# A change to a kernel

A Trainium2 kernel in raw Bass for eight cores. Each change is traced through the code before it is run; then its result is given, and at the end why.

## The inputs

From the reference program:

~~~python
D_MODEL = 1024
BATCH = 8
SEQ = 2048
DEPTH = 4
CTX_LEN = 256
GRID_W = 64
HEAD_DIM = 64
N_Q_HEADS = 8
N_KV_HEADS = 2
Q_PER_KV = N_Q_HEADS // N_KV_HEADS
ATTN_WIDTH = N_Q_HEADS * HEAD_DIM
KV_WIDTH = N_KV_HEADS * HEAD_DIM
POOL_WINDOWS = (2, 4, 8, 16)
N_POOL_GROUPS = len(POOL_WINDOWS)
POOL_WIDTH = D_MODEL - ATTN_WIDTH
POOL_GROUP_DIM = POOL_WIDTH // N_POOL_GROUPS
IN_WIDTH = ATTN_WIDTH + 2 * KV_WIDTH + POOL_WIDTH
MIX_WIDTH = ATTN_WIDTH + POOL_WIDTH
WINDOW = 128
Q_BLOCK = 128
ROPE_BASE = 10000.0
ROPE_FREQS = HEAD_DIM // 4
D_FF_DENSE = 2816
N_EXPERTS = 8
TOP_K = 2
D_FF_EXPERT = 3584
N_DENSE = (DEPTH + 1) // 2
N_MOE = DEPTH // 2
ALPHA = (2 * DEPTH) ** 0.25
BETA = (8 * DEPTH) ** -0.25
LN_EPS = 1e-6
NEG_INF = -1e30
kernel_name = "hybrid_pool_window_gqa_moe_dit"
def setup_inputs(seed: int = 0) -> dict:
    key = jax.random.key(seed)
    ks = jax.random.split(key, 24)
    nrm = jax.random.normal
    f32 = jnp.float32
    d = D_MODEL
    return {
        "x": nrm(ks[0], (BATCH, SEQ, d), f32),
        "c": nrm(ks[1], (BATCH, d), f32),
        "ctx": nrm(ks[2], (BATCH, CTX_LEN, d), f32),
        "c_ctx": nrm(ks[3], (d,), f32),
        "w_ada": nrm(ks[4], (DEPTH, d, 6 * d), f32) * (0.5 * d ** -0.5),
        "b_ada": nrm(ks[5], (DEPTH, 6 * d), f32) * 0.02,
        "w_in": nrm(ks[6], (DEPTH, d, IN_WIDTH), f32) * d ** -0.5,
        "w_pool": nrm(ks[7], (DEPTH, N_POOL_GROUPS, POOL_GROUP_DIM, POOL_GROUP_DIM), f32) * POOL_GROUP_DIM ** -0.5,
        "pool_scale": 1.0 + 0.02 * nrm(ks[8], (DEPTH, POOL_WIDTH), f32),
        "sink": 0.5 * nrm(ks[9], (DEPTH, N_Q_HEADS), f32),
        "w_out": nrm(ks[10], (DEPTH, MIX_WIDTH, d), f32) * (BETA * MIX_WIDTH ** -0.5),
        "ln_g": 1.0 + 0.02 * nrm(ks[11], (DEPTH, 2, d), f32),
        "ln_b": 0.02 * nrm(ks[12], (DEPTH, 2, d), f32),
        "dense_w1": nrm(ks[13], (N_DENSE, d, D_FF_DENSE), f32) * d ** -0.5,
        "dense_w3": nrm(ks[14], (N_DENSE, d, D_FF_DENSE), f32) * d ** -0.5,
        "dense_w2": nrm(ks[15], (N_DENSE, D_FF_DENSE, d), f32) * (BETA * D_FF_DENSE ** -0.5),
        "router": nrm(ks[16], (N_MOE, d, N_EXPERTS), f32) * d ** -0.5,
        "moe_w1": nrm(ks[17], (N_MOE, N_EXPERTS, d, D_FF_EXPERT), f32) * d ** -0.5,
        "moe_w3": nrm(ks[18], (N_MOE, N_EXPERTS, d, D_FF_EXPERT), f32) * d ** -0.5,
        "moe_w2": nrm(ks[19], (N_MOE, N_EXPERTS, D_FF_EXPERT, d), f32) * (BETA * D_FF_EXPERT ** -0.5),
    }
~~~

## The kernel

This version passes the check below. Parts that the changes do not touch are left out, as marked.

~~~python
import numpy as np
import ml_dtypes
from contextlib import ExitStack
from itertools import chain
import concourse.bass as bass
import concourse.mybir as mybir
from concourse.bass_utils import run_bass_kernel_spmd
F32 = mybir.dt.float32
BF16 = mybir.dt.bfloat16
I32 = mybir.dt.int32
U32 = mybir.dt.uint32
AF = mybir.ActivationFunctionType
ALU = mybir.AluOpType
AX = mybir.AxisListType
D = 1024
KC = 8
NLAT = 2048
NCTX = 256
T = NLAT + NCTX
DEPTH = 4
TGS = [(0, 512), (512, 512), (1024, 512), (1536, 512), (2048, 256)]
NTILE = T // 128
POOL_WINDOWS = (2, 4, 8, 16)
FC_DENSE = 22
FC_MOE = 28
NEXP = 8
ALPHA = (2 * DEPTH) ** 0.25
LN_EPS = 1e-6
# ... lines 29 to 35 stand in the diff
NRW = 6
NRX = 10
BASE = 16512
SBUF_END = 229344
STOP = None
FULLFILL = False
class Tok:
    __slots__ = ("key", "sem", "val", "clock")
    def __init__(self, key, sem, val, clock):
        self.key, self.sem, self.val, self.clock = key, sem, val, clock
class DSem:
    __slots__ = ("key", "sem", "cnt")
    def __init__(self, key, sem):
        self.key, self.sem, self.cnt = key, sem, 0
class Reg:
    __slots__ = ("name", "w", "r", "ds")
    def __init__(self, name, ds=None):
        self.name, self.w, self.r, self.ds = name, None, {}, ds
# ... lines 54 to 57 left out
def _emit(E, item, v=None):
    waits, fns, sem, inc = item
# ... lines 60 to 63 left out
    if isinstance(fns, dict):
        fns = fns[v]
    if callable(fns):
        fns = [fns]
# ... lines 68 to 70 left out
    if sem is not None:
        ins.then_inc(sem, inc)
class Sched:
# ... lines 74 to 80 left out
    def dsem(self, name):
        if name not in self.dsems:
            self.dsems[name] = DSem("d_" + name, self.es.enter_context(
                self.nc.semaphore("dsem_%s%s" % (self.tag, name))))
        return self.dsems[name]
    def _deps(self, E, R, W, skip=None):
# ... lines 87 to 101 left out
    def _waits(self, E, deps):
        out = {}
        for t in sorted(deps, key=lambda t: -t.val):
            if E.seen.get(t.key, 0) >= t.val:
                continue
            out[t.key] = (t.sem, t.val)
# ... lines 108 to 117 left out
    def op(self, en, fns, R=(), W=()):
        E = self.eng[en]
        waits = self._waits(E, self._deps(E, R, W))
        E.cnt += 1
        self._push(E, (waits, fns, E.sem, 1))
        clock = dict(E.seen)
        clock[E.name] = E.cnt
        t = Tok(E.name, E.sem, E.cnt, clock)
        for r in R:
            r.r[E.name] = t
        for w in W:
            w.w = t
            w.r = {}
        return t
    def raw(self, en, fns, R=()):
        E = self.eng[en]
        waits = self._waits(E, self._deps(E, R, ()))
        self._push(E, (waits, fns, None, 0))
    def dma(self, qn, fn, R=(), W=(), ds=None, batch=False):
        E = self.eng[qn]
        ds = ds if ds is not None else W[0].ds
        waits = self._waits(E, self._deps(E, R, W, ds.key if batch else None))
        ds.cnt += 16
        self._push(E, (waits, fn, ds.sem, 16))
        t = Tok(ds.key, ds.sem, ds.cnt, dict(E.seen))
        for r in R:
            r.r[t.key] = t
        for w in W:
            w.w = t
            w.r = {}
        return t
# ... lines 149 to 152 left out
    def all_seen(self):
        full = {E.name: E.cnt for E in self.eng.values()}
        full.update({d.key: d.cnt for d in self.dsems.values()})
        return full
class Buf:
    __slots__ = ("ap", "reg")
    def __init__(self, ap, reg):
        self.ap, self.reg = ap, reg
class Ring:
    def __init__(self, bufs):
        self.bufs, self.i = bufs, 0
    def next(self):
        b = self.bufs[self.i % len(self.bufs)]
        self.i += 1
        return b
# ... lines 168 to 170 left out
    def reg(self, lo, hi, name, ds=None):
# ... lines 172 to 192 left out
def MM(out, lhsT, rhs, st=True, sp=True):
    return lambda h: h.matmul(out, lhsT, rhs, start=st, stop=sp)
def TR(out, in_, ident):
    return lambda h: h.transpose(out, in_, ident)
def ACTF(out, in_, func, **kw):
    return lambda h: h.activation(out=out, in_=in_, func=func, **kw)
def TT(out, a, b, op):
    return lambda h: h.tensor_tensor(out=out, in0=a, in1=b, op=op)
def TS(out, a, s1, s2, op0, op1=None):
    if op1 is None:
        return lambda h: h.tensor_scalar(out=out, in0=a, scalar1=s1, scalar2=None, op0=op0)
    return lambda h: h.tensor_scalar(out=out, in0=a, scalar1=s1, scalar2=s2, op0=op0, op1=op1)
def STT(out, a, s, b, op0, op1):
    return lambda h: h.scalar_tensor_tensor(out=out, in0=a, scalar=s, in1=b, op0=op0, op1=op1)
def RED(out, in_, op, axis=None):
    return lambda h: h.tensor_reduce(out=out, in_=in_, axis=(axis or AX.X), op=op)
def RECIP(out, in_):
    return lambda h: h.reciprocal(out=out, in_=in_)
def COPY(out, in_):
    return lambda h: h.tensor_copy(out=out, in_=in_)
def MEMSET(ap, v):
    return lambda h: h.memset(ap, v)
# ... lines 215 to 218 left out
def DMA(out, in_, **kw):
    return lambda h: h.dma_start(out=out, in_=in_, **kw)
def run(gen):
    for _ in gen:
        pass
class Bufs:
    def __init__(self, items):
        self.free = [(0.0, n, b) for n, b in enumerate(items)]
        self.n = len(items)
class Ev:
    def __init__(self):
        self.t = None
def OP(*need):
    return ("op", need)
def ANY(*need):
    return ("any", need)
def GET(pool):
    return ("get", pool)
def WAIT(ev):
    return ("ev", ev)
def LAT(t):
    return ("lat", t)
SQRT, SILU = 0.301, 0.501
TABLE_OF = {SQRT: "sqrt", SILU: "silu"}
class Flow:
# ... lines 244 to 248 left out
    def put(self, pool, item):
        pool.free.append((self.t, pool.n, item))
        pool.n += 1
    def set(self, ev):
        ev.t = self.t
# ... lines 254 to 259 left out
    def run(self, gens):
        t0 = min(self.at["pe"], self.at["dve"])
        live = [[n, g, t0, None] for n, g in enumerate(gens)]
        for T in live:
            self._step(T, None)
        while live:
# ... lines 266 to 303 left out
            assert best is not None, "tasks wait for one another"
# ... lines 305 to 316 left out
def build():
# ... lines 318 to 320 left out
        return nc.dram_tensor(name, list(shape), dt, kind="ExternalInput").ap()
    def dscr(name, shape, dt=F32):
        return nc.dram_tensor(name, list(shape), dt, kind="Internal").ap()
    xin = din("xin", [T, D])
    cc_d = din("cc", [128, KC, 2])
    bada_d = din("bada", [2, DEPTH, 6 * D])
# ... lines 327 to 338 left out
    w_ada = din("w_adaT", [DEPTH, 12, 2, 128, 4 * 512])
# ... lines 340 to 350 left out
    MODD = dscr("MODD", [DEPTH, 6, 2, D])
    S = Sched(nc, es, "")
    AR = Arena()
# ... lines 354 to 359 left out
    def buf(name, shape, dt, off, dsn=None, ar=AR, sch=None):
        t, size = place(name, shape, dt, off)
        ds = (sch or S).dsem(dsn) if dsn else None
        r = ar.reg(off, off + size, name, ds) if ar is not None else Reg(name, ds)
        return Buf(t[:], r)
    def ring(name, n, shape, dt, off, dsn=None, ar=AR, sch=None):
        size = int(np.prod(shape[1:])) * (4 if dt in (F32, I32, U32) else 2)
        return Ring([buf(name, shape, dt, off + i * size, (dsn + str(i)) if dsn else None, ar, sch)
                     for i in range(n)])
    cpos = [0]
    def const(name, shape, dt):
        t, size = place(name, shape, dt, cpos[0])
        cpos[0] += (size + 31) // 32 * 32
        assert cpos[0] <= 10240
        return t[:]
    constR = Reg("const", S.dsem("const"))
    IDB = const("idb", [128, 128], BF16)
    IDF = const("idf", [128, 128], F32)
    MASK = const("mask", [128, 384], BF16)
    TRI = const("tri", [128, 256], BF16)
    EDGE = const("edge", [128, 64], F32)
    RC = const("rc", [128, 32], F32)
    PSC = const("psc", [128, DEPTH * 4], F32)
    SK = const("sk", [128, DEPTH * 8], F32)
    ROUT = const("rout", [128, 2 * KC * NEXP], F32)
    CC = const("cc", [128, KC, 2], F32)
    CCB = const("ccb", [128, KC, 2], BF16)
    MODC = const("modc", [128, DEPTH, 64], F32)
# ... lines 388 to 394 left out
    PT_ = const("ptmp", [128, 2, 6, NEXP], F32)
    DSTF = const("dstf", [128, 6, 2], F32)
    DST = [const("dst%d" % i, [128, 1], U32) for i in range(2 * NTILE)]
    GW = const("gw", [128, NTILE, 2], F32)
    CNT = const("cnt", [128, NEXP], F32)
    NIF = const("nif", [128, 2, NEXP, 4], F32)
# ... lines 401 to 406 stand in the diff
    ccR, lgR, m8R, rtR, dstR, gwR, cntR, niR = [Reg(n) for n in ("cc", "lg", "m8", "rt", "dst", "gw", "cnt", "ni")]
    modcR = [Reg("modc%d" % i) for i in range(DEPTH)]
    moddR = [[Reg("modd%d_%d" % (i, w)) for w in range(6)] for i in range(DEPTH)]
    bstR = Ring([Buf(BST[:, i], Reg("bst%d" % i)) for i in range(4)])
    SM = Ring([Buf(SMT[:, i], Reg("sm%d" % i)) for i in range(8)])
    HdR = [Reg("Hd%d" % i) for i in range(NTILE)]
    O_VEC, O_A, O_Z, O_HL, O_XN, O_DYN = 10240, 26624, 63488, 79872, 96256, 102400
    O_RW, O_TMP = 181248, 205824
    VEC = [buf("vec%d" % i, [128, D], F32, O_VEC + i * 4096, "vec%d" % i) for i in range(4)]
    At, _ = place("A", [128, KC, T], BF16, O_A)
    At = At[:]
    Ar = [[AR.reg(O_A + k * T * 2 + i * 256, O_A + k * T * 2 + (i + 1) * 256, "A%d_%d" % (k, i))
           for i in range(NTILE)] for k in range(KC)]
    def new_A_regs():
        for k in range(KC):
            for i in range(NTILE):
                lo = O_A + k * T * 2 + i * 256
                Ar[k][i] = AR.reg(lo, lo + 256, "A%d_%d" % (k, i))
    def a_regs(ks, t0, n):
        return [Ar[k][i] for k in ks for i in range(t0 // 128, (t0 + n) // 128)]
# ... lines 427 to 430 left out
    PSB = es.enter_context(nc.psum_tensor("PSB", [128, 4096], F32))
    BK = [Buf(PSB[:, i * 512:(i + 1) * 512], Reg("bk%d" % i)) for i in range(8)]
    PR = Ring(BK[:6])
    PR8 = Ring(BK)
    TRB = (BK[6], BK[7])
    first = True
    for dst, src in ((CC, cc_d), (IDB, idb_d), (IDF, idf_d), (MASK, mask_d), (TRI, tri_d), (EDGE, edge_d),
                     (RC, rc_d), (PSC, psc_d), (SK, sink_d), (ROUT, rout_d)):
# ... lines 439 to 444 stand in the diff
                buf("bad", [128, 512], F32, O_TMP + 4096, "bad"))
    def ada_load(B, l, c):
        wb = B[0].next()
        for hf in range(2):
            S.dma("pool", DMA(wb.ap[:, hf * 4:(hf + 1) * 4, :].rearrange("p k n -> p (k n)"), w_ada[l, c, hf]),
                  W=[wb.reg], batch=True)
        return wb
    def ada_step(B, l, c, wb, PR):
        which, half = c // 2, c % 2
        bad = B[2]
        S.dma("sp", DMA(bad.ap[0:2, :], bada_d[:, l, c * 512:(c + 1) * 512]), W=[bad.reg])
        pb = PR.next()
        S.op("pe", [MM(pb.ap[0:2, :], CCB[:, k, :], wb.ap[:, k, :], k == 0, k == KC - 1) for k in range(KC)],
             R=[wb.reg, ccR], W=[pb.reg])
        rw = B[1].next()
        if which in (1, 4):
# ... lines 461 to 464 left out
        if which in (0, 1, 3, 4):
            wi = (0, 1, 3, 4).index(which)
# ... lines 467 to 477 left out
    def ada_gen(items, pr):
        B = ada_bufs()
        loads = []
        n = len(items)
        for j in range(min(3, n)):
            loads.append(ada_load(B, *items[j]))
        for j in range(n):
            ada_step(B, items[j][0], items[j][1], loads[j], pr)
            if j + 3 < n:
                loads.append(ada_load(B, *items[j + 3]))
            yield
# ... lines 489 to 492 left out
        last = (l == DEPTH - 1 and sub == 1)
        which = 2 if sub == 0 else 5
# ... lines 495 to 503 left out
    F = Flow()
# ... lines 505 to 508 left out
        for hf in range(2):
# ... lines 510 to 519 left out
    class Bnd:
        def __init__(self, l, sub, src, nxt, P, route=None, start=None):
# ... lines 522 to 644 left out
        def route_tile(self, i, s, z, zp, mv):
# ... lines 646 to 678 left out
            F.put(P["XF"], xf)
            yield OP(("dve", 0.2))
            S.op("dve", COPY(LG[:, i, :], lb.ap[:, 0:NEXP]), R=[lb.reg], W=[lgR])
            F.put(P["LG"], lb)
            rt["xb"][i] = xb
            F.set(self.done[i])
# ... lines 685 to 691 stand in the diff
        src = zt.ap.unsqueeze(1).to_broadcast([128, 3, D])
        for e in range(NEXP):
# ... lines 694 to 700 stand in the diff
        toks = [old.w] if old.w is not None else []
        for k, t in old.r.items():
            toks.extend(t if k == "*" else [t])
        base.r["*"] = toks
        new.r["*"] = []
        XY[which] = new
# ... lines 707 to 719 left out
        P = z_rings()
# ... lines 721 to 744 left out
        for kk in range(2):
# ... lines 746 to 758 left out
        for kk in range(2):
# ... lines 760 to 806 left out
        items, E.cap = E.cap, outer
# ... lines 808 to 822 left out
    def moe_prefetch(S_, l, n_ar):
        RW = ring("rw", NRW, [128, 2, KC, 128], BF16, O_RW, "rw", n_ar, S_)
# ... lines 825 to 830 left out
    def moe_pass(S_, p, l, XdR, n_ar, pre=None):
# ... lines 832 to 836 left out
        E, ESP = S_.eng["pe"], S_.eng["sp"]
# ... lines 838 to 840 left out
        aet, _ = place("ae", [128, KC, CAP], BF16, 137216)
# ... lines 842 to 845 left out
        AEr = [Reg("ae%d" % g, S_.dsem("ae%d" % g)) for g in range(3)]
# ... lines 847 to 850 left out
        G = [mk("g", [128, CAP], BF16, o) for o in goff]
# ... lines 852 to 986 left out
        st = {"l": l, "i": l // 2, "W2": [], "n13": 3 * FC_DENSE}
# ... lines 988 to 1018 left out
        for ev in need:
# ... lines 1020 to 1024 left out
        wb = st["wb"][j]
        t0 = g * 768 + sub * 384
# ... lines 1027 to 1046 left out
        for hf in range(2):
# ... lines 1048 to 1052 left out
        for ev in evs:
# ... lines 1054 to 1058 left out
    def mixer_weights(l, st=None):
        st = {} if st is None else st
# ... lines 1061 to 1065 left out
        return st
    def mixer_alloc(st):
        l = st["l"]
        for j in range(12, 17):
            st["W"].append(buf("win", [128, KC, 128], BF16, 102400 + (j - 12) * 2048, "wuv"))
            S.dma("pool", DMA(st["W"][j].ap.rearrange("p k n -> p (k n)"), w_inx[l, j]), W=[st["W"][j].reg], batch=True)
# ... lines 1072 to 1078 stand in the diff
        st["TMP"] = Bufs([(tm[0], tm[1])])
    def in_proj_tasks(st, P, ready):
        l = st["l"]
        last = (l == DEPTH - 1)
        out = []
        for g in range(len(TGS)):
            t0, n = TGS[g]
# ... lines 1086 to 1091 left out
        return out
    def in_proj_unit(st, P, g, c, need):
        for ev in need:
            yield WAIT(ev)
        yield WAIT(st["ready"])
        t0, n = TGS[g]
# ... lines 1098 to 1104 stand in the diff
                    for k in range(KC)], R=st["wqkR"] + ar, W=[pa.reg])
        if g == 4:
            yield OP(("act", 0.4))
            S.op("act", ACTF(dst.ap, pa.ap[:, :n], AF.Copy, scale=qs), R=[pa.reg], W=[dst.reg])
            F.put(P["G1"], (pa, pb))
            return
# ... lines 1111 to 1121 left out
    def v_unit(st, P, i, need):
        for ev in need:
            yield WAIT(ev)
        yield WAIT(st["ready"])
        pb, p2 = yield GET(P["G1"])
        yield OP(("pe", 0.5))
# ... lines 1128 to 1311 stand in the diff
        for j in range(4):
            S.dma("pool", DMA(st["WO"][j].ap, w_out[l, j * 256:(j + 1) * 256, :].rearrange("(a p) n -> p a n", p=128)),
                  W=[st["WO"][j].reg], batch=True)
    def out_proj(st, i, bs):
        for hf in range(2):
            S.op("pe", [MM(bs[hf].ap, At[:, k, i * 128:(i + 1) * 128],
# ... lines 1318 to 1324 left out
    run(ada_gen([(0, c) for c in range(4)], PR))
    rest = [(0, c) for c in range(4, 12)] + [(1, c) for c in range(12)]
    mx = mixer_weights(0)
# ... lines 1328 to 1330 left out
    P = psum_pools(z_rings(), 0, 2, 2)
    bnd = Bnd(0, 0, None, (0, 0), P)
    tiles = bnd.tasks(range(NTILE))
    F.run(tiles + in_proj_tasks(mx, P, bnd.done))
    for l in range(DEPTH):
        last = (l == DEPTH - 1)
        moe = l % 2 == 1
# ... lines 1338 to 1355 stand in the diff
        op = ("psum", lambda i, bs, mx=mx: out_proj(mx, i, bs), 3.6, lambda i: [])
        if not moe:
            P = psum_pools(z_rings(), 0, 3, 1)
            P["OP"] = P["G1"]
            ff = dense_begin(l)
            b0 = Bnd(l, 0, op, (l, 1), P)
            t0 = b0.tasks(range(nt))
            free, vec, fin = Ev(), Ev(), Ev()
# ... lines 1364 to 1368 left out
            tasks = list(t0)
# ... lines 1370 to 1385 left out
            mx = nx
        else:
# ... lines 1388 to 1390 left out
            tasks = b0.tasks(range(nt))
# ... lines 1392 to 1395 left out
                before = after
            F.run(tasks)
            route_end(rt)
            YdR = moe_pass(S, 0, l, rt["XdR"], AR, pre)
            overflow(l, rt["XdR"])
            VEC[:] = [buf("vec%d" % j, [128, D], F32, O_VEC + j * 4096, "vec%d" % j) for j in range(4)]
# ... lines 1402 to 1409 stand in the diff
                    dst = DST[2 * i + kk]
                    S.dma("pool", lambda h, b=b, dst=dst: h.indirect_dma_start(
                        out=b.ap, out_offset=None, in_=Yd, in_offset=bass.IndirectOffsetOnAxis(dst, 0)),
                        R=[YdR, dstR], W=[b.reg])
                return y2
            if not last:
                mx = mixer_weights(l + 1)
# ... lines 1417 to 1420 left out
                tiles = bnd.tasks(range(nt))
# ... lines 1422 to 1425 left out
    for d in S.dsems.values():
        if d.key.startswith("d_z"):
            S.eng["sp"].h.wait_ge(d.sem, d.cnt)
# ... lines 1429 to 1431 left out
def _host_consts():
# ... lines 1433 to 1437 left out
    for p in range(128):
        d = p % 64
        blk = d // 16
        pos = row if blk < 2 else col
        ang = pos * freqs[d % 16]
        tabs[p, 0] = np.cos(ang)
        tabs[p, 1] = np.sin(ang) * (-1.0 if blk % 2 == 0 else 1.0)
# ... lines 1445 to 1452 stand in the diff
        for tt in range(hw):
            edge[:, gi, 0, tt] = 1.0 / (tt + hw)
        for ii in range(hw - 1):
            edge[:, gi, 1, ii] = 1.0 / (w - 1 - ii)
    tri = np.zeros((128, 256), np.float32)
    tri[:, 0:128] = (qi < j).astype(np.float32)
# ... lines 1459 to 1464 left out
    return dict(
        tabs=tabs,
        mask=mask.astype(ml_dtypes.bfloat16),
# ... lines 1468 to 1471 left out
        edge=edge.reshape(128, 64),
# ... lines 1473 to 1482 left out
    for kvg in range(2):
# ... lines 1484 to 1488 left out
    c_ = np.ascontiguousarray
# ... lines 1490 to 1500 left out
    wi = f(inp["w_in"])[:, :, _win_cols()].reshape(DEPTH, KC, 128, 17, 128)
# ... lines 1502 to 1526 left out
~~~

## The check

Each version is built for the chip and then run in the instruction-level simulator with its race detector on. The run must end, and the outputs must be finite and agree with the reference within bounds. A version can fail by a data race, a semaphore race, a deadlock, NaN or inf, wrong values, a read of memory that it has not written, or a refusal by the build. The simulator fills memory that was never written with NaN and refuses most reads of bytes that still belong to an earlier tile.

## Change 1, to the kernel above

~~~diff
--- before.py
+++ after.py
@@ -29,7 +29,7 @@
 LP = 2336
 ULAT = 8
 UCTX = 2072
-MASKNEG = -240000.0
+MASKBIG = 240000.0
 CAP = 1152
 REGION = 2 * CAP
 EGROUPS = [(0, 384), (384, 512), (896, 256)]
@@ -401,6 +401,7 @@
     NI = const("ni", [128, 2, NEXP, 4], I32)
     FLF = const("flf", [128, 2], F32)
     FLI = const("fli", [128, 2], I32)
+    NEG1 = const("neg1", [128, 128], F32)
     BST = const("bst", [128, 4, 12], F32)
     MV = const("mv", [128, 8, 4], F32)
     SMT = const("small", [128, 8, 4], F32)
@@ -439,6 +440,8 @@
         S.dma("sp", DMA(dst, src), W=[constR], batch=True)
     for b in BK:
         S.op("dve", MEMSET(b.ap, 0.0), W=[b.reg])
+    neg1R = Reg("neg1")
+    S.op("pool", MEMSET(NEG1, -1.0), W=[neg1R])
     S.op("act", ACTF(CCB, CC, AF.Silu), R=[constR], W=[ccR])
     def ada_bufs():
         return (ring("wa", 3, [128, KC, 512], BF16, O_RW, "wa"), ring("rows", 2, [128, 512], F32, O_TMP, "rows"),
@@ -685,7 +688,7 @@
     XY = {"x": Reg("Xd"), "y": Reg("Yd")}
     def fill_rows(which):
         dt = BF16 if which == "x" else F32
-        zt = buf("zero", [128, D], dt, O_XN, "zero")
+        zt = buf("zero", [128, D], dt, 102400, "zero")
         S.op("pool", MEMSET(zt.ap, 0.0), W=[zt.reg])
         lo, hi = (0, CAP if not FULLFILL else REGION) if which == "x" else (0, REGION)
         dst = Xd if which == "x" else Yd
@@ -694,7 +697,8 @@
             for r in range(e * REGION + lo, e * REGION + hi, 384):
                 S.dma("sp", DMA(dst[r:r + 384, :].rearrange("(j p) d -> p j d", p=128), src),
                       R=[zt.reg], W=[XY[which]], ds=zt.reg.ds, batch=True)
-                yield
+                yield LAT(5.0)
+                yield OP(("sp", 0.1))
     def epoch(which, name):
         old = XY[which]
         base, new = Reg(name + "b"), Reg(name)
@@ -1072,7 +1076,10 @@
         st["wuvR"] = [w.reg for w in st["W"][12:]]
         st["Q"] = [[buf("Q", [128, n], BF16, 112640 + c * T * 2 + t0 * 2) for t0, n in TGS] for c in range(4)]
         st["K"] = [[buf("K", [128, n], BF16, 131072 + c * T * 2 + t0 * 2) for t0, n in TGS] for c in range(2)]
-        st["V"] = [buf("V", [128, 128], BF16, 140288 + i * 256) for i in range(NTILE)]
+        st["VT"] = buf("V", [128, NTILE, 130], BF16, 140288)
+        st["V"] = [Buf(st["VT"].ap[:, i, :], Reg("V%d" % i)) for i in range(NTILE)]
+        ones = st["VT"].ap.rearrange("p t (g d) -> p (t g) d", g=2)[:, :, 64:65]
+        S.op("pool", MEMSET(ones, 1.0), W=[st["VT"].reg] + [v.reg for v in st["V"]])
         st["TAB"] = buf("TAB", [128, 2, NLAT], F32, 163584, "tab")
         S.dma("sp", DMA(st["TAB"].ap, tabs_d), W=[st["TAB"].reg])
         tm = ring("tmp", 2, [128, 512], F32, O_TMP).bufs
@@ -1098,7 +1105,7 @@
         W, TAB = st["W"], st["TAB"]
         ar = a_regs(range(KC), t0, n)
         dst = st["Q"][c][g] if c < 4 else st["K"][c - 4][g]
-        qs = 0.125 if c < 4 else 1.0
+        qs = -0.125 if c < 4 else 1.0
         pa, pb = yield GET(P["G1"])
         yield OP(("pe", 1.9 if g < 4 else 1.0))
         S.op("pe", [MM(pa.ap[:, :n], W[c].ap[:, k, :], At[:, k, t0:t0 + n], k == 0, k == KC - 1)
@@ -1128,184 +1135,306 @@
         S.op("pe", [MM(pb.ap[:, 0:128], At[:, k, i * 128:(i + 1) * 128], st["W"][16].ap[:, k, :], k == 0, k == KC - 1)
                     for k in range(KC)], R=st["wuvR"] + [Ar[k][i] for k in range(KC)], W=[pb.reg])
         yield OP(("act", 0.3))
-        S.op("act", ACTF(st["V"][i].ap, pb.ap[:, 0:128], AF.Copy), R=[pb.reg], W=[st["V"][i].reg])
+        S.op("act", ACTF(st["V"][i].ap.rearrange("p (g d) -> p g d", g=2)[:, :, 0:64],
+                         pb.ap[:, 0:128].rearrange("p (g d) -> p g d", g=2), AF.Copy),
+             R=[pb.reg, st["VT"].reg], W=[st["V"][i].reg])
         F.put(P["G1"], (pb, p2))
-    def pool_run(st):
+    def ada_tasks(items, P):
+        B = ada_bufs()
+        P["WA"] = Bufs(B[0].bufs)
+        return [ada_task(B, l, c, P) for l, c in items]
+    def ada_task(B, l, c, P):
+        which, half = c // 2, c % 2
+        bad = B[2]
+        wb = yield GET(P["WA"])
+        yield OP(("pool", 1.1))
+        for hf in range(2):
+            S.dma("pool", DMA(wb.ap[:, hf * 4:(hf + 1) * 4, :].rearrange("p k n -> p (k n)"), w_ada[l, c, hf]),
+                  W=[wb.reg], batch=True)
+        yield LAT(14.0)
+        b = yield GET(P["X"])
+        yield OP(("pe", 2.6))
+        S.dma("sp", DMA(bad.ap[0:2, :], bada_d[:, l, c * 512:(c + 1) * 512]), W=[bad.reg])
+        S.op("pe", [MM(b.ap[0:2, :], CCB[:, k, :], wb.ap[:, k, :], k == 0, k == KC - 1) for k in range(KC)],
+             R=[wb.reg, ccR], W=[b.reg])
+        F.put(P["WA"], wb)
+        rw = B[1].next()
+        yield LAT(1.0)
+        yield OP(("dve", 0.65))
+        if which in (1, 4):
+            S.op("dve", STT(rw.ap[0:2, :], b.ap[0:2, :], 1.0, bad.ap[0:2, :], ALU.add, ALU.add),
+                 R=[b.reg, bad.reg], W=[rw.reg])
+        else:
+            S.op("dve", TT(rw.ap[0:2, :], b.ap[0:2, :], bad.ap[0:2, :], ALU.add), R=[b.reg, bad.reg], W=[rw.reg])
+        if which >= 2:
+            S.dma("sp", DMA(MODD[l, which, :, half * 512:(half + 1) * 512], rw.ap[0:2, :]),
+                  R=[rw.reg], W=[moddR[l][which]] if half == 0 else [], ds=rw.reg.ds)
+            t = rw.reg.r[rw.reg.ds.key]
+            moddR[l][which].r.setdefault("*", [])
+            moddR[l][which].r["*"] = moddR[l][which].r["*"] + [t]
+        if which in (0, 1, 3, 4):
+            wi = (0, 1, 3, 4).index(which)
+            yield OP(("pe", 0.4))
+            S.op("pe", [MM(b.ap[:, j * 2:j * 2 + 2], rw.ap[0:2, j * 128:(j + 1) * 128], IDF[0:2, 0:2])
+                        for j in range(4)], R=[rw.reg, constR], W=[b.reg])
+            o = wi * 16 + half * 8
+            yield OP(("dve", 0.2))
+            S.op("dve", COPY(MODC[:, l, o:o + 8], b.ap[:, 0:8]), R=[b.reg], W=[modcR[l]])
+        F.put(P["X"], b)
+    def mixer_tasks(st, ada, fill):
         l = st["l"]
         last = (l == DEPTH - 1)
-        GO = range(4) if last else range(5)
+        nqb = 16 if last else NTILE
+        ngo = 4 if last else 5
+        P = {"SC": Bufs([(BK[0], BK[1]), (BK[2], BK[3])]), "PT": Bufs([BK[4], BK[5]]),
+             "OB": Bufs([BK[6]]), "X": Bufs([BK[7]])}
+        o = 145472
+        P["P"] = Bufs([buf("p", [128, 640], BF16, o + j * 1280) for j in range(4)])
+        P["PS"] = Bufs([buf("pt", [128, 640], BF16, o + (4 + j) * 1280) for j in range(5)])
+        o += 9 * 1280
+        P["ON"] = Bufs([buf("on", [128, 512], BF16, o + j * 1024) for j in range(4)])
+        o += 4096
+        gsm = [buf("gs", [128, 16], F32, o + j * 64) for j in range(6)]
+        gmr = [[Reg("gm%d_%d" % (j, k)) for k in range(4)] for j in range(6)]
+        for j in range(6):
+            for r in gmr[j]:
+                r.r["*"] = list(gsm[j].reg.r.get("*", []))
+        ev = {"u": [Ev() for _ in range(5)], "ug": [Ev() for _ in range(4)], "d": [Ev() for _ in range(4)],
+              "qb": [Ev() for _ in range(NTILE)]}
+        ucount = [0] * 4
+        Us = [buf("U", [128, LP], F32, O_Z + j * 9344) for j in range(4)]
+        Sw = buf("Sw", [128, LP], F32, O_VEC)
+        Dd = buf("Dd", [128, T], BF16, O_VEC + 9344)
+        WPt = buf("wp", [128, 4, 128], BF16, O_VEC + 13952, "wp")
+        TMPS = buf("edge", [128, 32], F32, O_VEC + 14976)
         LPE = (ULAT + NLAT + 8) if last else LP
         seqs = ((ULAT, 0, NLAT),) if last else ((ULAT, 0, NLAT), (UCTX, NLAT, NCTX))
         pads = ((0, ULAT), (ULAT + NLAT, LPE)) if last else ((0, ULAT), (ULAT + NLAT, UCTX), (UCTX + NCTX, LP))
-        Us = [buf("U", [128, LP], F32, 144896), buf("U", [128, LP], F32, 154240)]
-        U2 = buf("U", [128, LP], F32, 163584)
-        U3 = buf("U", [128, LP], F32, 195200)
-        Us += [U2, U3]
-        Dd = buf("Dd", [128, T], BF16, O_RW)
-        Sw = buf("Sw", [128, LP], F32, O_RW + 4608)
-        WPt = buf("wp", [128, 4, 128], BF16, 172928, "wp")
-        TMPS = buf("edge", [128, 32], F32, 174080)
         S.dma("pool", DMA(WPt.ap, w_pool[l].rearrange("g d e -> d g e")), W=[WPt.reg])
-        def proj(gi):
-            Up = Us[gi]
+        UR = [[Reg("u%d_%d" % (gi, g)) for g in range(5)] for gi in range(4)]
+        for gi in range(4):
             for lo, hi in pads:
-                S.op("dve", MEMSET(Up.ap[:, lo:hi], 0.0), W=[Up.reg])
-            for g in GO:
-                t0, n = TGS[g]
-                pb = PR.next()
-                S.op("pe", [MM(pb.ap[:, :n], st["W"][12 + gi].ap[:, k, :], At[:, k, t0:t0 + n], k == 0, k == KC - 1)
-                            for k in range(KC)], R=st["wuvR"] + a_regs(range(KC), t0, n), W=[pb.reg])
-                u0 = ULAT + t0 if g < 4 else UCTX
-                S.op("act", ACTF(Up.ap[:, u0:u0 + n], pb.ap[:, :n], AF.Copy), R=[pb.reg], W=[Up.reg])
-        def diff(gi):
-            w = POOL_WINDOWS[gi]
-            hw = w // 2
-            Up = Us[gi]
-            S.op("dve", TT(Sw.ap[:, 0:LPE - 1], Up.ap[:, 0:LPE - 1], Up.ap[:, 1:LPE], ALU.add), R=[Up.reg], W=[Sw.reg])
-            sh, ext = 2, LPE - 1
-            while sh < w:
-                ext -= sh
-                S.op("dve", TT(Sw.ap[:, 0:ext], Sw.ap[:, 0:ext], Sw.ap[:, sh:sh + ext], ALU.add), R=[Sw.reg], W=[Sw.reg])
-                sh *= 2
-            for bu, bd, n in seqs:
-                S.op("dve", STT(Dd.ap[:, bd:bd + n], Sw.ap[:, bu - hw:bu - hw + n], 1.0 / w,
-                                Up.ap[:, bu:bu + n], ALU.mult, ALU.subtract), R=[Sw.reg, Up.reg], W=[Dd.reg])
-                e0 = (gi * 2 + 0) * 8
-                S.op("dve", TT(TMPS.ap[:, 0:hw], Sw.ap[:, bu - hw:bu], EDGE[:, e0:e0 + hw], ALU.mult),
-                     R=[Sw.reg, constR], W=[TMPS.reg])
-                S.op("dve", TT(Dd.ap[:, bd:bd + hw], TMPS.ap[:, 0:hw], Up.ap[:, bu:bu + hw], ALU.subtract),
-                     R=[TMPS.reg, Up.reg], W=[Dd.reg])
-                if hw > 1:
-                    e1 = (gi * 2 + 1) * 8
-                    c0 = n - hw + 1
-                    S.op("dve", TT(TMPS.ap[:, 8:8 + hw - 1], Sw.ap[:, bu + c0 - hw:bu + n - hw],
-                                   EDGE[:, e1:e1 + hw - 1], ALU.mult), R=[Sw.reg, constR], W=[TMPS.reg])
-                    S.op("dve", TT(Dd.ap[:, bd + c0:bd + n], TMPS.ap[:, 8:8 + hw - 1], Up.ap[:, bu + c0:bu + n],
-                                   ALU.subtract), R=[TMPS.reg, Up.reg], W=[Dd.reg])
-        def mix(gi):
-            for g in GO:
-                t0, n = TGS[g]
-                pb = PR.next()
-                S.op("pe", MM(pb.ap[:, :n], WPt.ap[:, gi, :], Dd.ap[:, t0:t0 + n]), R=[WPt.reg, Dd.reg], W=[pb.reg])
-                S.op("act", ACTF(At[:, 4 + gi, t0:t0 + n], pb.ap[:, :n], AF.Identity,
-                                 scale=PSC[:, l * 4 + gi:l * 4 + gi + 1]), R=[pb.reg, constR], W=a_regs([4 + gi], t0, n))
-        for gi in range(4):
-            proj(gi)
-        for gi in range(4):
-            diff(gi)
-            mix(gi)
-    def attention(st, side=None, every=6):
-        l = st["l"]
-        last = (l == DEPTH - 1)
-        nqb = 16 if last else NTILE
-        Q, K, V = st["Q"], st["K"], st["V"]
-        PF = [buf("pf", [128, 640], F32, 144896 + j * 2560) for j in range(2)]
-        PN = [buf("pn", [128, 640], BF16, 150016 + j * 1280) for j in range(3)]
-        PTs = [buf("pt", [128, 640], BF16, 153856 + j * 1280) for j in range(3)]
-        SC = [(PSB[:, j * 1024:(j + 1) * 1024], [BK[2 * j].reg, BK[2 * j + 1].reg]) for j in range(2)]
-        PTP = [BK[4], BK[5]]
-        OB = [BK[6], BK[7]]
-        pairs = [(lc, qb, hh) for lc in range(4) for qb in range(nqb) for hh in range(2)]
-        info = {}
-        def kcols(kb):
-            return K[0]
-        def kap(kvg, p0, a, b):
-            out = []
-            while a < b:
-                g = min(a // 512, 4)
-                t0, n = TGS[g]
-                e = min(b, t0 + n)
-                out.append((K[kvg][g].ap[p0:p0 + 64, a - t0:e - t0], K[kvg][g].reg, a, e))
-                a = e
-            return out
-        def stage1(pi):
-            lc, qb, hh = pairs[pi]
-            kvg = lc // 2
-            head = lc * 2 + hh
-            p0 = hh * 64
-            sc, scr = SC[pi % 2]
+                S.op("pool", MEMSET(Us[gi].ap[:, lo:hi], 0.0), W=[Us[gi].reg])
+            for r in UR[gi]:
+                r.w = Us[gi].reg.w
+                r.r["*"] = list(Us[gi].reg.r.get("*", []))
+        def u_unit(g, h):
+            t0, n = TGS[g]
+            sc = yield GET(P["SC"])
+            u0 = ULAT + t0 if g < 4 else UCTX
+            yield OP(("pe", 3.7 if g < 4 else 1.9))
+            for q in range(2):
+                gi = 2 * h + q
+                S.op("pe", [MM(sc[q].ap[:, :n], st["W"][12 + gi].ap[:, k, :], At[:, k, t0:t0 + n], k == 0, k == KC - 1)
+                            for k in range(KC)], R=st["wuvR"] + a_regs(range(KC), t0, n), W=[sc[q].reg])
+            if h == 1:
+                F.set(ev["u"][g])
+            for q in range(2):
+                gi = 2 * h + q
+                e = yield ANY(("act", 0.56), ("dve", 0.62))
+                dst = Us[gi].ap[:, u0:u0 + n]
+                S.op(e, ACTF(dst, sc[q].ap[:, :n], AF.Copy) if e == "act" else COPY(dst, sc[q].ap[:, :n]),
+                     R=[sc[q].reg], W=[UR[gi][g]])
+                ucount[gi] += 1
+                if ucount[gi] == ngo:
+                    F.set(ev["ug"][gi])
+            F.put(P["SC"], sc)
+        def pool_diff():
+            for gi in range(4):
+                w = POOL_WINDOWS[gi]
+                hw = w // 2
+                Up = Us[gi]
+                ur = [Up.reg] + UR[gi]
+                yield WAIT(ev["ug"][gi])
+                yield OP(("pool", 5.4))
+                S.op("pool", TT(Sw.ap[:, 0:LPE - 1], Up.ap[:, 0:LPE - 1], Up.ap[:, 1:LPE], ALU.add), R=ur, W=[Sw.reg])
+                sh, ext = 2, LPE - 1
+                while sh < w:
+                    ext -= sh
+                    yield OP(("pool", 5.4))
+                    S.op("pool", TT(Sw.ap[:, 0:ext], Sw.ap[:, 0:ext], Sw.ap[:, sh:sh + ext], ALU.add),
+                         R=[Sw.reg], W=[Sw.reg])
+                    sh *= 2
+                yield OP(("dve", 2.8))
+                for bu, bd, n in seqs:
+                    S.op("dve", STT(Dd.ap[:, bd:bd + n], Sw.ap[:, bu - hw:bu - hw + n], 1.0 / w,
+                                    Up.ap[:, bu:bu + n], ALU.mult, ALU.subtract), R=[Sw.reg] + ur, W=[Dd.reg])
+                yield OP(("pool", 1.5))
+                for bu, bd, n in seqs:
+                    e0 = (gi * 2 + 0) * 8
+                    S.op("pool", TT(TMPS.ap[:, 0:hw], Sw.ap[:, bu - hw:bu], EDGE[:, e0:e0 + hw], ALU.mult),
+                         R=[Sw.reg, constR], W=[TMPS.reg])
+                    S.op("pool", TT(Dd.ap[:, bd:bd + hw], TMPS.ap[:, 0:hw], Up.ap[:, bu:bu + hw], ALU.subtract),
+                         R=[TMPS.reg] + ur, W=[Dd.reg])
+                    if hw > 1:
+                        e1 = (gi * 2 + 1) * 8
+                        c0 = n - hw + 1
+                        S.op("pool", TT(TMPS.ap[:, 8:8 + hw - 1], Sw.ap[:, bu + c0 - hw:bu + n - hw],
+                                        EDGE[:, e1:e1 + hw - 1], ALU.mult), R=[Sw.reg, constR], W=[TMPS.reg])
+                        S.op("pool", TT(Dd.ap[:, bd + c0:bd + n], TMPS.ap[:, 8:8 + hw - 1], Up.ap[:, bu + c0:bu + n],
+                                        ALU.subtract), R=[TMPS.reg] + ur, W=[Dd.reg])
+                for e_ in ev["u"][:ngo]:
+                    yield WAIT(e_)
+                for g in range(ngo):
+                    t0, n = TGS[g]
+                    b = yield GET(P["X"])
+                    yield OP(("pe", 0.4))
+                    S.op("pe", MM(b.ap[:, :n], WPt.ap[:, gi, :], Dd.ap[:, t0:t0 + n]), R=[WPt.reg, Dd.reg], W=[b.reg])
+                    yield OP(("act", 0.56))
+                    S.op("act", ACTF(At[:, 4 + gi, t0:t0 + n], b.ap[:, :n], AF.Identity,
+                                     scale=PSC[:, l * 4 + gi:l * 4 + gi + 1]), R=[b.reg, constR],
+                         W=a_regs([4 + gi], t0, n))
+                    F.put(P["X"], b)
+                F.set(ev["d"][gi])
+        groups = {}
+        def blocks(qb):
+            if qb >= 16:
+                return []
+            return list(range(max(qb - 1, 0), min(qb + 1, 15) + 1))
+        def pair(qb, kvg, j):
+            G = groups[qb, kvg]
+            head = kvg * 4 + j
+            lc, p0 = head // 2, (head % 2) * 64
             gq = min(qb // 4, 4)
-            t0 = TGS[gq][0]
-            Qb = Q[lc][gq]
-            Qh = Qb.ap[p0:p0 + 64, qb * 128 - t0:(qb + 1) * 128 - t0]
-            if qb >= 16:
-                kb0, kb1, nb = 0, -1, 0
-            else:
-                kb0, kb1 = max(qb - 1, 0), min(qb + 1, 15)
-                nb = (kb1 - kb0 + 1) * 128
-            lo = 512 - nb
-            fns, kregs = [], []
+            Qb = st["Q"][lc][gq]
+            q0 = qb * 128 - TGS[gq][0]
+            Qh = Qb.ap[p0:p0 + 64, q0:q0 + 128]
+            kb = blocks(qb)
+            nb = len(kb) * 128
+            nk, lo = nb + 256, 512 - nb
+            tiles = kb + [16, 17]
+            gs, gm = gsm[G["i"]], gmr[G["i"]][j]
+            sc = yield GET(P["SC"])
+            yield OP(("pe", 0.75))
+            sap = PSB[:, 0:1024] if sc[0] is BK[0] else PSB[:, 1024:2048]
+            fns, regs = [], [Qb.reg, constR, neg1R]
             if nb:
                 mm_ = []
-                if kb0 == qb - 1:
+                if kb[0] == qb - 1:
                     mm_.append((lo, 0))
-                if kb1 == qb + 1:
+                if kb[-1] == qb + 1:
                     mm_.append((512 - 128, 256))
-                segs = kap(kvg, p0, kb0 * 128, (kb1 + 1) * 128)
-                for ii, (kk, kr, a, b) in enumerate(segs):
-                    o = lo + a - kb0 * 128
-                    fns.append(MM(sc[:, o:o + b - a], Qh, kk, ii == 0, False))
-                    kregs.append(kr)
+                a, end, first = kb[0] * 128, (kb[-1] + 1) * 128, True
+                while a < end:
+                    g = a // 512
+                    e_ = min(end, (g + 1) * 512)
+                    Kb = st["K"][kvg][g]
+                    oc = lo + a - kb[0] * 128
+                    fns.append(MM(sap[:, oc:oc + e_ - a], Qh, Kb.ap[p0:p0 + 64, a - g * 512:e_ - g * 512], first, False))
+                    regs.append(Kb.reg)
+                    a, first = e_, False
                 for ii, (c_, mo) in enumerate(mm_):
-                    fns.append(MM(sc[:, c_:c_ + 128], IDB, MASK[:, mo:mo + 128], False, ii == len(mm_) - 1))
-            fns.append(MM(sc[:, 512:768], Qh, K[kvg][4].ap[p0:p0 + 64, :], True, True))
-            kregs.append(K[kvg][4].reg)
-            S.op("pe", fns, R=[Qb.reg, constR] + kregs, W=scr)
-            sm = SM.next()
-            skh = SK[:, l * 8 + head:l * 8 + head + 1]
-            nk = nb + 256
-            S.op("dve", RED(sm.ap[:, 0:1], sc[:, lo:768], ALU.max), R=scr, W=[sm.reg])
-            S.op("dve", TS(sm.ap[:, 1:2], sm.ap[:, 0:1], skh, -1.0, ALU.max, ALU.mult), R=[sm.reg, constR], W=[sm.reg])
-            pf = PF[pi % 2]
-            S.op("act", ACTF(pf.ap[:, 0:nk], sc[:, lo:768], AF.Exp, bias=sm.ap[:, 1:2], accum_out=sm.ap[:, 2:3]),
-                 R=scr + [sm.reg], W=[pf.reg, sm.reg])
-            sm2 = SM.next()
-            S.op("act", ACTF(sm2.ap[:, 0:1], skh, AF.Exp, bias=sm.ap[:, 1:2]), R=[sm.reg, constR], W=[sm2.reg])
-            info[pi] = (nk, nb, kb0, kb1, sm, sm2)
-        def stage1b(pi):
-            nk, nb, kb0, kb1, sm, sm2 = info[pi]
-            pf = PF[pi % 2]
-            S.op("dve", TT(sm2.ap[:, 1:2], sm2.ap[:, 0:1], sm.ap[:, 2:3], ALU.add), R=[sm.reg, sm2.reg], W=[sm2.reg])
-            S.op("dve", RECIP(sm2.ap[:, 3:4], sm2.ap[:, 1:2]), R=[sm2.reg], W=[sm2.reg])
-            pn = PN[pi % 3]
-            S.op("dve", TS(pn.ap[:, 0:nk], pf.ap[:, 0:nk], sm2.ap[:, 3:4], None, ALU.mult),
-                 R=[pf.reg, sm2.reg], W=[pn.reg])
-        def stage2(pi):
-            nk, nb, kb0, kb1 = info[pi][:4]
-            pn, ptp, pt = PN[pi % 3], PTP[pi % 2], PTs[pi % 3]
-            pv = ptp.ap.bitcast(BF16)
-            S.op("pe", [TR(pv[:, jb * 128:(jb + 1) * 128], pn.ap[:, jb * 128:(jb + 1) * 128], IDB)
-                        for jb in range(nk // 128)], R=[pn.reg, constR], W=[ptp.reg])
-            S.op("act", ACTF(pt.ap[:, 0:nk], pv[:, 0:nk], AF.Copy), R=[ptp.reg], W=[pt.reg])
-        def stage3(pi):
-            lc, qb, hh = pairs[pi]
-            kvg = lc // 2
-            nk, nb, kb0, kb1 = info[pi][:4]
-            p0 = hh * 64
-            pt = PTs[pi % 3]
-            ob = OB[(pi // 2) % 2]
-            tiles = (list(range(kb0, kb1 + 1)) if nb else []) + [16, 17]
-            S.op("pe", [MM(ob.ap[p0:p0 + 64, 0:128], V[tiles[jb]].ap[:, kvg * 64:(kvg + 1) * 64],
-                           pt.ap[:, jb * 128:(jb + 1) * 128], jb == 0, jb == len(tiles) - 1)
+                    fns.append(MM(sap[:, c_:c_ + 128], IDB, MASK[:, mo:mo + 128], False, ii == len(mm_) - 1))
+            fns.append(MM(sap[:, 512:768], Qh, st["K"][kvg][4].ap[p0:p0 + 64, :]))
+            regs.append(st["K"][kvg][4].reg)
+            sk = l * 8 + head
+            fns.append(MM(sap[:, 768:769], NEG1[0:1, :], SK[0:1, sk:sk + 1]))
+            S.op("pe", fns, R=regs, W=[b.reg for b in sc])
+            yield OP(("dve", 0.78))
+            S.op("dve", RED(gs.ap[:, j:j + 1], sap[:, lo:769], ALU.min), R=[b.reg for b in sc], W=[gm])
+            G["m"] += 1
+            if G["m"] == 4:
+                F.set(G["mev"])
+            pb = yield GET(P["P"])
+            yield OP(("act", 0.78))
+            S.op("act", ACTF(pb.ap[:, 0:nk], sap[:, lo:768], AF.Exp, bias=gs.ap[:, j:j + 1], scale=-1.0),
+                 R=[b.reg for b in sc] + [gm], W=[pb.reg])
+            F.put(P["SC"], sc)
+            tb = yield GET(P["PT"])
+            yield OP(("pe", 0.42))
+            tv = tb.ap.bitcast(BF16)
+            S.op("pe", [TR(tv[:, jb * 128:(jb + 1) * 128], pb.ap[:, jb * 128:(jb + 1) * 128], IDB)
+                        for jb in range(nk // 128)], R=[pb.reg, constR], W=[tb.reg])
+            F.put(P["P"], pb)
+            ps = yield GET(P["PS"])
+            e = yield ANY(("act", 0.7), ("dve", 0.7))
+            S.op(e, ACTF(ps.ap[:, 0:nk], tv[:, 0:nk], AF.Copy) if e == "act" else COPY(ps.ap[:, 0:nk], tv[:, 0:nk]),
+                 R=[tb.reg], W=[ps.reg])
+            F.put(P["PT"], tb)
+            if j == 0:
+                G["ob"] = yield GET(P["OB"])
+                F.set(G["oev"])
+            else:
+                yield WAIT(G["oev"])
+            ob = G["ob"]
+            yield OP(("pe", 0.42))
+            S.op("pe", [MM(ob.ap[:, j * 65:(j + 1) * 65], ps.ap[:, jb * 128:(jb + 1) * 128],
+                           st["V"][tiles[jb]].ap[:, kvg * 65:(kvg + 1) * 65], jb == 0, jb == len(tiles) - 1)
                         for jb in range(len(tiles))],
-                 R=[pt.reg] + [V[i].reg for i in tiles], W=[ob.reg])
-            if hh == 1:
-                S.op("act", ACTF(At[:, lc, qb * 128:(qb + 1) * 128], ob.ap[:, 0:128], AF.Copy),
-                     R=[ob.reg], W=[Ar[lc][qb]])
-        n = len(pairs)
-        for step in range(n + 3):
-            if step < n:
-                stage1(step)
-            if 0 <= step - 1 < n:
-                stage1b(step - 1)
-            if 0 <= step - 2 < n:
-                stage2(step - 2)
-            if 0 <= step - 3 < n:
-                stage3(step - 3)
-            if side is not None and step % every == every - 1:
-                next(side, None)
-        if side is not None:
-            run(side)
+                 R=[ps.reg, st["VT"].reg] + [st["V"][i].reg for i in tiles], W=[ob.reg])
+            F.put(P["PS"], ps)
+            G["n"] += 1
+            if G["n"] == 4:
+                F.set(G["ev"])
+        def group(qb, kvg):
+            G = groups[qb, kvg]
+            gs, gm = gsm[G["i"]], gmr[G["i"]]
+            sk = l * 8 + kvg * 4
+            yield WAIT(G["mev"])
+            yield OP(("dve", 0.2))
+            S.op("dve", TT(gs.ap[:, 4:8], gs.ap[:, 0:4], SK[:, sk:sk + 4], ALU.add), R=gm + [constR], W=[gs.reg])
+            yield OP(("act", 0.25))
+            S.op("act", ACTF(gs.ap[:, 8:12], gs.ap[:, 4:8], AF.Exp), R=[gs.reg], W=[gs.reg])
+            yield WAIT(G["ev"])
+            if kvg == 0:
+                groups[qb]["on"] = yield GET(P["ON"])
+                F.set(groups[qb]["ev"])
+            else:
+                yield WAIT(groups[qb]["ev"])
+            on, ob = groups[qb]["on"], G["ob"]
+            yield OP(("dve", 1.0))
+            ov = ob.ap[:, 0:260].rearrange("p (h d) -> p h d", h=4)
+            S.op("dve", TT(gs.ap[:, 12:16], ov[:, :, 64], gs.ap[:, 8:12], ALU.add), R=[ob.reg, gs.reg], W=[gs.reg])
+            S.op("dve", RECIP(gs.ap[:, 12:16], gs.ap[:, 12:16]), R=[gs.reg], W=[gs.reg])
+            S.op("dve", TT(on.ap[:, kvg * 256:(kvg + 1) * 256].rearrange("p (h d) -> p h d", h=4), ov[:, :, 0:64],
+                           gs.ap[:, 12:16].unsqueeze(2).to_broadcast([128, 4, 64]), ALU.mult),
+                 R=[ob.reg, gs.reg], W=[on.reg])
+            F.put(P["OB"], ob)
+            groups[qb]["n"] += 1
+            if groups[qb]["n"] < 2:
+                return
+            yield WAIT(ev["u"][min(qb // 4, 4)])
+            b = yield GET(P["X"])
+            yield OP(("pe", 0.35))
+            bv = b.ap.bitcast(BF16)
+            S.op("pe", [TR(bv[:, c * 128:(c + 1) * 128], on.ap[:, c * 128:(c + 1) * 128], IDB) for c in range(4)],
+                 R=[on.reg, constR], W=[b.reg])
+            F.put(P["ON"], on)
+            e = yield ANY(("act", 0.56), ("dve", 0.6))
+            dst = At[:, 0:4, qb * 128:(qb + 1) * 128]
+            sv = bv[:, 0:512].rearrange("p (c n) -> p c n", c=4)
+            S.op(e, ACTF(dst, sv, AF.Copy) if e == "act" else COPY(dst, sv), R=[b.reg], W=[Ar[c][qb] for c in range(4)])
+            F.put(P["X"], b)
+            F.set(ev["qb"][qb])
+        def filler():
+            for e_ in ev["u"][:ngo]:
+                yield WAIT(e_)
+            yield OP(("sp", 0.1))
+            yield from fill_rows(fill)
+        units = [u_unit(g, h) for g in range(ngo) for h in range(2)]
+        order = list(range(nqb)) if last else [16, 17] + list(range(16))
+        tasks = units[0:2]
+        nu = 2
+        i = 0
+        for qb in order:
+            groups[qb] = {"n": 0, "ev": Ev()}
+            for kvg in range(2):
+                groups[qb, kvg] = {"i": i % 6, "m": 0, "n": 0, "mev": Ev(), "ev": Ev(), "oev": Ev()}
+                i += 1
+                tasks.append(group(qb, kvg))
+                for j in range(4):
+                    tasks.append(pair(qb, kvg, j))
+                    if j in (1, 3) and nu < len(units):
+                        tasks.append(units[nu])
+                        nu += 1
+        if nu < len(units):
+            tasks += units[nu:]
+        tasks.append(pool_diff())
+        if ada:
+            tasks += ada_tasks(ada, P)
+        if fill is not None:
+            tasks.append(filler())
+        return tasks
     def wout_load(st):
         l = st["l"]
         st["WO"] = [buf("wout", [128, 2, D], BF16, 163584 + j * 4096, "wout") for j in range(4)]
@@ -1338,18 +1467,14 @@
         nt = 16 if last else NTILE
         if STOP == "proj":
             return nc
-        pool_run(mx)
         wout_load(mx)
-        AB = Ring(BK[4:6])
+        ada, fill = [], None
         if l == 0:
-            side = chain(ada_gen(rest, AB), fill_rows("x"))
-        elif l == 1:
-            side = chain(ada_gen([(2, c) for c in range(12)], AB), fill_rows("y"))
-        elif l == 2:
-            side = ada_gen([(3, c) for c in range(12)], AB)
-        else:
-            side = None
-        attention(mx, side, 6 if l == 0 else 8)
+            ada, fill = rest, "x"
+        elif l < DEPTH - 1:
+            ada, fill = [(l + 1, c) for c in range(12)], ("y" if l == 1 else None)
+        F.run(mixer_tasks(mx, ada, fill))
+        VEC[:] = [buf("vec%d" % j, [128, D], F32, O_VEC + j * 4096, "vec%d" % j) for j in range(4)]
         if STOP == "attn":
             return nc
         vec_loads(l, 0)
@@ -1402,8 +1527,8 @@
             vec_loads(l, 1)
             new_A_regs()
             P = psum_pools(z_rings(), 0, 2, 2)
-            GA = ring("ga", 2, [128, D], F32, 144896, "ga").bufs
-            GB = ring("gb", 2, [128, D], F32, 153088, "gb").bufs
+            GA = ring("ga", 2, [128, D], F32, 145472, "ga").bufs
+            GB = ring("gb", 2, [128, D], F32, 153664, "gb").bufs
             P["GA"] = Bufs([(GA[0], GB[0]), (GA[1], GB[1])])
             def gather(i, y2, YdR=YdR):
                 for kk, b in enumerate(y2):
@@ -1445,8 +1570,8 @@
     qi = np.arange(128)[:, None]
     j = np.arange(128)[None, :]
     mask = np.zeros((128, 384), np.float32)
-    mask[:, 0:128] = np.where(j >= qi, 0.0, MASKNEG)
-    mask[:, 256:384] = np.where(j <= qi, 0.0, MASKNEG)
+    mask[:, 0:128] = np.where(j >= qi, 0.0, MASKBIG)
+    mask[:, 256:384] = np.where(j <= qi, 0.0, MASKBIG)
     edge = np.zeros((128, 4, 2, 8), np.float32)
     for gi, w in enumerate(POOL_WINDOWS):
         hw = w // 2
~~~

### Trace

1. Hunks in order.
   - `MASKNEG` becomes `MASKBIG` (positive), and `NEG1` (512 B const) is added with a pool memset.
   - The `zero` buffer moves to 102400, and `fill_rows` yields flow steps.
   - V becomes one tile `VT` [128,18,130] with ones columns and per-tile regs; Q scale becomes -0.125.
   - `ada_tasks` is added. `mixer_tasks` replaces `pool_run` and `attention`, with banks 0-3 as SC, 4-5 PT, 6 OB, 7 X.
   - VEC is re-registered after the mixer; GA/GB move to 145472/153664; the host mask changes sign.

2. Const space. The printed consts through MODC are 256+512+768+512+256+128+64+128+512+64+32+1024 = 4256. Later ones are PT_ 384, DSTF 64, DST 36*32 = 1152, GW 160, CNT 32, NIF 256, NI 256, FLF and FLI 64, NEG1 512, BST 192, MV 128, SMT 128 = 3328. The total is 7584 against 10240. Seven omitted lines must fit in 2656 B; LG takes 576 of that. The total cannot be completed from what is printed.

3. Sign algebra. Q carries -0.125, so PSUM holds -s, and the mask adds +240000. `RED(... ALU.min)` over `lo:769` gives -max(s, sink), because column 768 is `NEG1 x SK` = -sink. `AF.Exp` with scale=-1.0 and bias gs gives exp(s - max); a masked entry gives 0. The group adds SK to gs, which is sink - max, and exponentiates it as the sink term. The rotary lines are omitted, but a single `qs` feeds the tile as before. The algebra agrees.

4. Does the start flag of the sink matmul wipe a partial sum? In bank 1 of the SC pair, `sap[:, 512:768]` is a complete group, then column 768 is written with start. The PSUM page of the Trainium skill says only bits are cleared and data stays. Nothing accumulates there afterwards. In bank 0, the second K segment uses start False onto clear bits and overwrites; the mask then adds.
   - For qb=0: kb=[0,1], nb=256, lo=256, nk=512, mask at 384.
   - For qb=3: kb=[2,3,4], lo=128, segments 256-511 and 512-639, masks at 128 and 384.
   - For qb=16: lo=512, read 512:769. Every column read is written.

5. Row tiles. For odd heads the context matmul reads partitions 64-127, and the sink matmul reads partition 0, both into one bank, back to back on PE. The same skill page says two TensorE writes from different row tiles of one tiling mode into one bank x quadrant can collide. Here K=64 and K=1 need not be the same mode. Both writes sit on the in-order PE queue, and the TensorE page says matmuls start and end in program order. Whether the check models this is not shown, so a hardware doubt remains.

6. PV. Each head writes `ob[:, j*65:(j+1)*65]` in one contiguous op, start on its first block. Heads use disjoint columns, and each head's group closes before another opens, so bit clearing is harmless. The fourth ends at 260 < 512. `ov[:, :, 64]` is the row sum from the ones column. The DVE reads one PSUM operand per op.

7. Who writes V's ones? `MEMSET(ones, 1.0)` covers columns 64 and 129 of all 18 tiles, with W on VT and every `V%d`. `v_unit` writes 0:64 and 65:129 after that. The PV matmul names VT and V[i] as reads. A later allocation sees the readers through VT.reg. VT ends at 140288+4680 = 144968, below 145472, and the GA move keeps off it.

8. Layout. p is 9*1280 to 156992, on to 161088, gs to 161472, under WO at 163584. U runs from 63488 to 63488+4*9344 = 100864. In VEC, Sw 10240-19584, Dd to 24192, wp to 25216, TMPS to 25344, below 26624. VEC is re-registered before `vec_loads`; z rings are reallocated by `z_rings()`, with the MoE call inside omitted lines.

9. Are U writes under `UR` lost to later allocations? `pool_diff` reads `ur`, which holds both Up.reg and all UR regs, so its pool and DVE reads follow the writes and are recorded in Up.reg. Later owners wait for those, and the writes precede them. UR inherits the memset token as `r.w`. Pads 0-8, 2056-2072, 2328-2336 plus data cover LP; the last layer covers 0-2064.

10. At overwrites. `u_unit` sets ev["u"][g] after the h=1 matmuls. Could h=0 still be unissued? Units are listed h=0 first and draw SC in list order; the Flow selection lines are omitted. Attention writes At tiles after u of its group, and pool mixes after all u. The zero buffer at 102400 overlays W[12] and W[13] and is created lazily after the same events, so its WAR tokens exist.

11. Small slots. gsm cycles six groups. Its reuse before the old group ends would need 24 pairs ahead of OB, while SC+P+PT+PS hold 2+4+2+5 = 13. RED to gm and the bias reads are ordered by gm; the final DVE ops on gs.reg come after all four pairs, so the next allocation is covered.

12. Cycle of waits. qb 16 and 17 wait for ev["u"][4], from units[9]. Units 2-9 sit inside the first four groups, two each, ahead of later pairs. ON has 4 slots and only two are held then. OB is held by one group; its four pairs need PS slots, five in all, in list order. X is held by one task at a time and its holder waits for no event. The assert would fire only if Flow let later groups overtake by many pairs.

13. Ada. `bad` is single, but X is held from its DMA to the DVE add, so no second load can be issued in between. Both halves' MODD stores are appended to moddR in order. WA slots return after the matmul is emitted, and reg tracking covers the rest.

14. Pool work. GpSimd TT touches only SBUF (Sw, U, Dd, TMPS, EDGE). Self-dependent Sw steps pass through Sw.reg, for which `_waits` drops only tokens already seen. Dd goes DVE, then pool, then PE, each through Dd.reg.

15. Output. `on` columns are head*64; transposed chunk c lands in At[:, c] with head pairs in 0-63 and 64-127, the old layout. Four bf16 transposes fill 512 of 1024 slots.

16. Weighing. No certain fault emerged. The riskiest new access is the zero fill over W[12], closed by the ev["u"] waits and lazy allocation. Residual risks are omitted Flow ordering, const space and the row-tile pair. A pass is the forecast.

Verdict before the run: it passes the check (chance of passing: 77 in 100).

### Result

The version passed the check.

## Why change 1 passed

A near version failed with a data race:

~~~text
RaceCondition: Single-core race (core 0)
WRITE(vec0_68_110) without proper synchronization with prior op READ(Sw_310_13846) which is Pool instruction #307, but this WRITE is only synchronized with Pool instructions through #297. The current op is SDMA packets on HWDGE queue of SP (qSPDynamicHW) engines 0,1,2,3,4,5,6,7,8,9,10,11,12,13,14,15 (#242 on engine 0).
Prior Instruction I-15920 :  PL TensorTensor out=[dt.float32@Sw_310_13846_set:[[2336, 128], [1, 2333]]] in=[dt.float32@Sw_310_13846_set:[[2336, 128], [1, 2333]], dt.float32@Sw_310_13846_set+2:[[2336, 128], [1, 2333]]] op=AluOpType.add  update:S[sem_pool]++1
[cut]
~~~

From that version to this one:

~~~diff
--- before.py
+++ after.py
@@ -1475,4 +1475,5 @@
             ada, fill = [(l + 1, c) for c in range(12)], ("y" if l == 1 else None)
         F.run(mixer_tasks(mx, ada, fill))
+        VEC[:] = [buf("vec%d" % j, [128, D], F32, O_VEC + j * 4096, "vec%d" % j) for j in range(4)]
         if STOP == "attn":
             return nc
@@ -1527,6 +1528,6 @@
             new_A_regs()
             P = psum_pools(z_rings(), 0, 2, 2)
-            GA = ring("ga", 2, [128, D], F32, 144896, "ga").bufs
-            GB = ring("gb", 2, [128, D], F32, 153088, "gb").bufs
+            GA = ring("ga", 2, [128, D], F32, 145472, "ga").bufs
+            GB = ring("gb", 2, [128, D], F32, 153664, "gb").bufs
             P["GA"] = Bufs([(GA[0], GB[0]), (GA[1], GB[1])])
             def gather(i, y2, YdR=YdR):
~~~

Sw is allocated at `O_VEC`, bytes 10240 to 19584, while vec0 holds 10240 to 14336. In this scheduler a DMA waits only for tokens held by the `Reg` it names. The old vec0 `Reg` never receives the Pool accesses recorded on `Sw.reg`, so `vec_loads(l, 0)` through it would miss them.

The line `VEC[:] = [buf("vec%d" % j, ...` after `F.run(mixer_tasks(...))` makes new Regs by `ar.reg` once those accesses are recorded. The body of `Arena.reg` is left out; the result is consistent with it handing tokens of overlapping Regs to the new one.

The near version lacks that line. Its message names the pair: the SP-queue WRITE of vec0 against Pool #307, a READ of Sw in the in-place add at offset 2 (`sh` = 2, width 2335 - 2 = 2333), with Pool synchronised only through #297. The deciding rule comes from the code's Reg tracking; the race from the message.

The GA/GB move is separate: VT ends at 144968, 72 bytes past the old GA start of 144896. No printed run reports a fault there; that overlap on its own is not run.

The trace in hindsight. Step 8 decided it: it put Sw over VEC and noted "VEC is re-registered before `vec_loads`", without saying that the old Regs lack Sw's tokens. Step 16 named the zero fill as the riskiest access instead. Step 10 is false in "overlays W[12] and W[13]" for the `"x"` fill: BF16 zero is 2048 bytes, 102400 to 104448, W[12] alone; only the F32 `"y"` fill, 4096 bytes, covers both. Step 11's figure of 24 pairs is too high: with list order kept, reuse of a gsm slot needs the 20 pairs of the five groups between and the reusing pair, 21, still more than 13. Steps 10, 11 and 12 rest on Flow's omitted selection lines, step 2 on omitted consts. The pass settles the const space, the absence of a wait cycle and the ordering under this check; it leaves step 5's row-tile doubt open for the chip.

To carry over. When a change places temporary buffers over long-lived ones in a scheduler that tracks hazards per region object, check that the long-lived buffers get new region objects after the temporaries' last access and before their next write.
